# A change to a kernel

A Trainium2 kernel in raw Bass. Each change is traced through the code before it is run; then its result is given, and at the end why.

## The inputs

From the reference program:

~~~python
D_MODEL = 1024
BATCH = 1
SEQ = 512
DEPTH = 1
HEAD_DIM = 64
MOBA_HEADS = D_MODEL // (2 * HEAD_DIM)
DIFF_HEADS = D_MODEL // (4 * HEAD_DIM)
MOBA_WIDTH = MOBA_HEADS * HEAD_DIM
DIFF_QK_WIDTH = DIFF_HEADS * 2 * HEAD_DIM
DIFF_V_DIM = 2 * HEAD_DIM
DIFF_WIDTH = DIFF_HEADS * DIFF_V_DIM
MIX_WIDTH = MOBA_WIDTH + DIFF_WIDTH
IN_PROJ_WIDTH = 3 * MOBA_WIDTH + 2 * DIFF_QK_WIDTH + DIFF_WIDTH
MOBA_BLOCK = 256
MOBA_TOPK = 3
MOBA_QCHUNK = 32
DENSE_QBLOCK = 128
FFN_HIDDEN = ((8 * D_MODEL + 3 * 256 - 1) // (3 * 256)) * 256
ROPE_THETA = 10000.0
RMS_EPS = 1e-6
kernel_name = "hymba_moba_diffattn_swiglu"
_drawn_inputs = setup_inputs
def setup_inputs(seed: int = 0) -> dict:
    key = jax.random.key(seed)
    ks = jax.random.split(key, 17)
    f32 = jnp.float32
    def nrm(k, shape, scale):
        return jax.random.normal(k, shape, f32) * scale
    def gain(k, shape):
        return 1.0 + 0.02 * jax.random.normal(k, shape, f32)
    L = DEPTH
    return {
        "x": jax.random.normal(ks[0], (BATCH, SEQ, D_MODEL), f32),
        "attn_norm": gain(ks[1], (L, D_MODEL)),
        "w_in": nrm(ks[2], (L, D_MODEL, IN_PROJ_WIDTH), D_MODEL ** -0.5),
        "moba_q_norm": gain(ks[3], (L, HEAD_DIM)),
        "moba_k_norm": gain(ks[4], (L, HEAD_DIM)),
        "diff_q_norm": gain(ks[5], (L, HEAD_DIM)),
        "diff_k_norm": gain(ks[6], (L, HEAD_DIM)),
        "lambda_q1": nrm(ks[7], (L, HEAD_DIM), 0.1),
        "lambda_k1": nrm(ks[8], (L, HEAD_DIM), 0.1),
        "lambda_q2": nrm(ks[9], (L, HEAD_DIM), 0.1),
        "lambda_k2": nrm(ks[10], (L, HEAD_DIM), 0.1),
        "diff_subln": gain(ks[11], (L, DIFF_V_DIM)),
        "w_out": nrm(ks[12], (L, MIX_WIDTH, D_MODEL), MIX_WIDTH ** -0.5),
        "ffn_norm": gain(ks[13], (L, D_MODEL)),
        "w_gate": nrm(ks[14], (L, D_MODEL, FFN_HIDDEN), D_MODEL ** -0.5),
        "w_up": nrm(ks[15], (L, D_MODEL, FFN_HIDDEN), D_MODEL ** -0.5),
        "w_down": nrm(ks[16], (L, FFN_HIDDEN, D_MODEL), FFN_HIDDEN ** -0.5),
    }
def setup_inputs(seed=0):
    import zlib
    import numpy as np
    out = dict(_drawn_inputs(seed))
    spreads = {}
    factors = {'attn_norm': 2.757,
     'moba_q_norm': 8.0,
     'moba_k_norm': 8.0,
     'diff_q_norm': 4.857,
     'diff_k_norm': 4.754,
     'lambda_k1': 2.926,
     'lambda_q2': 7.528,
     'lambda_k2': 8.0,
     'diff_subln': 4.741,
     'ffn_norm': 4.152}
    for name, (base, spread) in spreads.items():
        noise = np.random.default_rng([zlib.crc32(name.encode()), seed]).standard_normal(out[name].shape)
        drawn = base * np.exp(spread * noise) if base else spread * noise
        out[name] = __import__('jax').numpy.asarray(drawn.astype(out[name].dtype))
    for name, factor in factors.items():
        out[name] = (out[name] * factor).astype(out[name].dtype)
    return out
~~~

## The kernel

This version passes the check below. Parts that the changes do not touch are left out, as marked.

~~~python
from contextlib import ExitStack
import concourse.bass as bass
from concourse import mybir
ALU = mybir.AluOpType
ACT = mybir.ActivationFunctionType
AX = mybir.AxisListType
F32 = mybir.dt.float32
F32R = mybir.dt.float32r
U32 = mybir.dt.uint32
P = 128
SEQ = 512
D = 1024
FFN = 2816
HEAD = 64
EPS = 1e-6
BLOCK = 256
TT = SEQ // P
KT = D // P
PAIRS = 8
MOBA_PAIRS = 4
FT = FFN // P
LAMBDA_INIT = 0.8 - 0.6 * 1.0
Q_GAIN, K_GAIN = KT, KT + PAIRS
RSQRT_OPS = 9
# ... lines 25 to 30 stand in the diff
def score_at(qt):
    return 2 * P if qt == 0 else 0
OUT_BANKS = ((0, 1, 7, 2), (4, 5, 6, 3))
G_OUT = 3 * PAIRS
G_FFN = G_OUT + KT
# ... lines 36 to 38 left out
HALF = SEQ // 2
KTH = KT // 2
SLOTS = 4
assert FT % 2 == 0
assert SEQ // BLOCK == 2, "MoBA is causal attention for two blocks only"
# ... lines 44 to 54 left out
PLACE = {q: n for n, q in enumerate(ORDER)}
PRODUCTS = len(ORDER)
AGAIN = SLOTS
FIRST = ((4, 0, 0), (4, 1, 1), (5, 0, 2), (5, 1, 3), (2, 0, 0), (2, 1, 1), (3, 0, 2), (3, 1, 3))
SUM_ORDER = [(u, n) for u in range(1, UNITS) for n in (1, 2, 3, 4)]
SUM_AT = {s: n + 1 for n, s in enumerate(SUM_ORDER)}
# ... lines 61 to 74 left out
def build(nc, x, wt, vec, gain2, lams, ident_in, mask_in, cos_in, sin_in, out):
    with ExitStack() as ctx:
        cursor = [16512]
        def place(name, shape, dt, at=None):
            n = 4
            for s in shape[1:]:
                n *= s
            if at is None:
                at = cursor[0]
                cursor[0] += n
            return nc.alloc_sbuf_tensor_at(name, shape, dt, offset=at), at
        def sem(name):
            return ctx.enter_context(nc.semaphore(name))
        X, _ = place("residual", [P, TT, D], F32)
        RAW, _ = place("w_raw", [P, 4, D], F32)
        WH, at_wh = place("w_hi", [P, 4, D], F32R)
        WL, at_wl = place("w_lo", [P, 4, D], F32R)
        ident, _ = place("ident", [P, P], F32)
        mask, _ = place("mask", [P, P], F32)
        cosT, at_cos = place("cos", [P, SEQ], F32)
        sinT, _ = place("sin", [P, SEQ], F32)
        small, _ = place("small", [P, 256], F32)
        QG, at_tmp = place("q_gained", [P, SEQ], F32)
        QR, _ = place("q_rotated", [P, SEQ], F32)
        QS, _ = place("q_roped", [P, SEQ], F32)
        KG, _ = place("k_gained", [P, SEQ], F32)
        KR, _ = place("k_rotated", [P, SEQ], F32)
        KS, _ = place("k_roped", [P, SEQ], F32)
        VT, _ = place("v_by_dim", [P, SEQ], F32)
        C1, _ = place("q1_kept", [P, SEQ], F32, at_tmp)
        V3, _ = place("q167_kept", [P, SEQ], F32, at_tmp + 2048)
        V2A, _ = place("q16_kept_0", [P, SEQ], F32, at_tmp + 2 * 2048)
        G0, _ = place("gate_first", [P, SEQ], F32, at_tmp + 3 * 2048)
        T1, _ = place("w_sum_1", [P, D], F32, at_tmp + 4 * 2048)
        U1, _ = place("up_second", [P, SEQ], F32, at_tmp + 6 * 2048)
        WO, _ = place("w_out_parts", [P, 2, D], F32R, at_tmp)
        KB = 1024
# ... lines 112 to 114 left out
        SC, _ = place("h2_sum_parts", [P, 5, 2, KTH, HALF], F32R, r0 + SHIFT)
        LATE = [place(f"down_raw_{n}", [P, D], F32, r0 + (4 * n if n < 5 else 34) * KB)[0] for n in range(6)]
        SN, _ = place("hidden_sums", [P, UNITS, HALF], F32, r0 + 22 * KB)
        RAW1, _ = place("w_raw_odd", [P, 4, D], F32, r0 + 40 * KB + SHIFT)
        G1, _ = place("gate_second", [P, SEQ], F32, r0 + 56 * KB + SHIFT)
        U0, _ = place("up_first", [P, SEQ], F32, r0 + 58 * KB + SHIFT)
        V2B, _ = place("q16_kept_1", [P, SEQ], F32, r0 + 60 * KB + SHIFT)
        HID, _ = place("hidden", [P, FT, SEQ], F32, r0 + 62 * KB + SHIFT)
        A1, _ = place("h2_first_parts", [P, 2, KT, HALF], F32R, r0 + 106 * KB + SHIFT)
        AR, _ = place("hidden_parts", [P, SLOTS, 2, SEQ], F32R, r0 + 106 * KB + 512)
        T2, _ = place("w_sum_2", [P, D], F32, at_cos)
        V2 = (V2A, V2B)
        r2 = r1 + 32 * KB
        VF, _ = place("v_turned", [P, TT, P], F32, r2)
        QF, _ = place("q_ready", [P, SEQ], F32, r2 + 8 * KB)
# ... lines 130 to 136 stand in the diff
        HN2, _ = place("h2_normed", [P, TT, D], F32, r2)
        JUNK2, _ = place("squares2", [P, D], F32, r2 + 16 * KB)
        G2, _ = place("ffn_gain", [P, D], F32, r2 + 20 * KB)
        r3 = r2 + 24 * KB
        H2R, _ = place("h2_by_dim", [P, KT, SEQ], F32, r3)
        SR, _ = place("h2_sums", [P, 4, KTH, HALF], F32, r2 + 2 * KB + SHIFT)
        PT, _ = place("probsT", [P, 2, TT, SEQ], F32, r3)
        JUNK, _ = place("squares", [P, 2, D], F32, r3 + 16 * KB)
        PR0, _ = place("probs_0", [P, 2, SEQ], F32, at_wh + 3 * 4 * D)
        PR1, _ = place("probs_1", [P, 2, SEQ], F32, at_wl + 3 * 4 * D)
        PR = (PR0, PR1)
        VEC = small[:, 0:28]
        IND = small[:, 26:28]
        NA = small[:, 32:48]
        NY = small[:, 64:80]
        NZ = small[:, 80:96]
        RQ = small[:, 96:104]
        SUM = small[:, 104:112]
        RS = small[:, 112:120]
        MX = small[:, 120:128]
        NB = small[:, 128:136]
        SS = small[:, 136:140]
        SO = small[:, 140:144]
# ... lines 160 to 164 left out
        EX = small[:, 160:176]
        EO = small[:, 176:180]
        XR = small[:, 180:184]
        ps = ctx.enter_context(nc.psum_tensor("ps", [P, 8, SEQ], F32))
# ... lines 169 to 196 left out
        qk_newton = sem("qk_newton_step")
        o_newton = sem("o_newton_step")
        h2_newton = sem("h2_newton_step")
        ex_ready = sem("eps_scaled")
# ... lines 201 to 219 left out
        msr_s = sem("mean_square_rows")
        msr_ev = sem("mean_square_rows_evacuated")
        rq_s = sem("q_scale_ready")
        kbc_s = sem("k_rstd_spread_ready")
# ... lines 224 to 236 left out
        pt_ev = sem("probsT_ready")
        pv_s = sem("heads_out")
# ... lines 239 to 241 left out
        mh_s, ml_s = sem("mixed_hi_ready"), sem("mixed_lo_ready")
# ... lines 243 to 255 left out
        def from_(t, n):
            return not isinstance(t, int) or t >= n
        def turned(t, qt, a, moba):
            if moba:
                return t * 8 + (2 * qt + a + 1)
# ... lines 261 to 266 stand in the diff
            return (RAW, RAW1)[u % 2][:, ROLES.index(role)]
        def unit_raw_wait(engine, u, role):
            n = ROLES.index(role)
            if u % 2:
                engine.wait_ge(raw1_in[n], 16 * (u // 2 + 1))
# ... lines 272 to 292 left out
        def hidden_block(rows, tokens, first, count):
            f = 2 * first + rows
            qs = slice(tokens * HALF, (tokens + 1) * HALF)
            return HID[:, f:f + 2 * count - 1:2, qs]
        def hidden_source(q, c):
# ... lines 298 to 300 left out
            rows, tokens = {"P1": (0, 0), "P2": (1, 0), "P7": (0, 1), "P4": (1, 1)}[q]
            return hidden_block(rows, tokens, 2 * c, m)
        def hidden_part(s, part):
            m = chunk_pairs(s % CHUNKS)
            return AR[:, s % SLOTS, part, 0:m * HALF].rearrange("p (f q) -> p f q", q=HALF)
# ... lines 306 to 320 left out
        def _(sp):
# ... lines 322 to 325 left out
            def rotate(dst, src, evac, pool, done, p):
# ... lines 327 to 329 left out
                for b in range(4):
                    sp.dma_start(dst[32 * b:32 * b + 32], src[32 * (b ^ 1):32 * (b ^ 1) + 32]).then_inc(done, 16)
# ... lines 332 to 383 left out
            for u in range(UNITS):
                for role in ROLES:
                    unit_load(u, role)
                if u == 0:
                    sp.wait_ge(o_turn, PAIRS - MOBA_PAIRS)
# ... lines 389 to 392 left out
            for n, (tt, half, added) in enumerate(((0, 0, 1), (1, 0, 1), (0, 1, 2), (1, 1, 2), (2, 1, 3), (3, 1, 3),
                                                   (2, 0, 4), (3, 0, 5))):
                sp.wait_ge(y_add, added)
                sp.dma_start(out[tt, :, half * SEQ:(half + 1) * SEQ],
                             X[:, tt, half * SEQ:(half + 1) * SEQ]).then_inc(stored, 16)
# ... lines 398 to 415 left out
        def _(act):
            def split_hi(slot, loads):
                act.wait_ge(raw_in[slot], loads * 16)
                nc.scalar.activation(WH[:, slot], RAW[:, slot], ACT.Copy).then_inc(w_hi, 1)
# ... lines 420 to 423 left out
            def out_hi(g):
                if g == RING3:
# ... lines 426 to 428 left out
                    nc.scalar.activation(WO[:, 0], RAW[:, 3], ACT.Copy).then_inc(w_hi, 1)
                else:
# ... lines 431 to 433 left out
                    nc.scalar.activation(H1[:, k:k + 2, 0], RAW[:, g % 4].rearrange("p (k n) -> p k n", k=2),
                                         ACT.Copy).then_inc(w_hi, 1)
            def product_hi(n):
# ... lines 437 to 447 left out
                nc.scalar.activation(WH[:, n % SLOTS], product_source(n), ACT.Copy).then_inc(c_hi, 1)
            def evacuate(p, j, bank, SQ, G, ev, col, evs, o_used):
                act.wait_ge(w_used, p * 3 + (j + 1))
                if from_(p, 1):
                    act.wait_ge(ms_s, p)
                if o_used:
                    act.wait_ge(o_sq, p - (MOBA_PAIRS + 1))
                nc.scalar.activation(SQ[:], ps[:, bank], ACT.Square).then_inc(ev, 1)
                if from_(p, 1):
                    act.wait_ge(evs, p * 3)
                nc.scalar.activation(G[:], ps[:, bank], ACT.Copy, scale=VEC[:, bass.ds(p + col, 1)]).then_inc(ev, 1)
            def q_evac(p, o_used):
                evacuate(p, 0, 0, SQQ, QG, q_ev, Q_GAIN, q_step, o_used)
            def k_evac(p, o_used):
                evacuate(p, 1, 1, SQK, KG, k_ev, K_GAIN, k_step, o_used)
            def v_evac(p):
                act.wait_ge(w_used, p * 3 + 3)
                if from_(p, 1):
                    act.wait_ge(v_turn, p)
                nc.scalar.activation(VT[:], ps[:, 0], ACT.Copy).then_inc(v_ev, 1)
            def mean_square_copy(p):
# ... lines 469 to 476 stand in the diff
                    W = (qt + 1) * P
                    at = score_at(qt)
                    for a in range(2):
                        i = 2 * qt + a
                        if qt >= 2:
                            act.wait_ge(pt_s, turned(t, qt - 2, a, moba))
                        elif from_(t, 1):
                            moba_before = t - 1 < MOBA_PAIRS if isinstance(t, int) else moba
                            act.wait_ge(pt_s, turned(t - 1, qt + 2, a, moba_before))
                        nc.scalar.activation(PR[qt % 2][:, a, 0:W], ps[:, 2 + a, at:at + W], ACT.Exp,
                                             bias=NB[:, i:i + 1], scale=RQ[:, i:i + 1],
                                             accum_out=SUM[:, i:i + 1]).then_inc(ex_s, 1)
            def pt_copy(t, qt, moba):
                for a in maps(moba):
                    act.wait_ge(pt_s, turned(t, max(qt, 1) if moba else qt, a, moba))
                    if from_(t, 1):
                        act.wait_ge(pv_s, t)
                    bank, at = 4 + (a if moba else qt % 2), turned_at(qt, moba)
                    nc.scalar.activation(PT[:, a, 0:qt + 1, qt * P:(qt + 1) * P],
                                         ps[:, bank, at:at + (qt + 1) * P].rearrange("p (k q) -> p k q", q=P),
                                         ACT.Copy).then_inc(pt_ev, 1)
            def o_squares(t):
                act.wait_ge(pv_s, t + 1)
                act.wait_ge(ms_s, min(t + 2, PAIRS) if isinstance(t, int) else t + 2)
                for qt in range(TT):
                    qs = slice(qt * P, (qt + 1) * P)
                    ins = nc.scalar.activation(SQQ[:, qs], ps[:, 6, qs], ACT.Square, accum_out=SO[:, qt:qt + 1])
                ins.then_inc(o_sq, 1)
            def mix_hi(t, moba):
                if moba:
                    act.wait_ge(pv_s, t + 1)
                    nc.scalar.activation(MIX[:, t, 0], ps[:, 6], ACT.Copy).then_inc(mh_s, 1)
                else:
                    act.wait_ge(o_turn, t - (MOBA_PAIRS - 1))
                    nc.scalar.activation(MIX[:, t, 0], ps[:, 6], ACT.Copy, scale=SUBG).then_inc(mh_s, 1)
# ... lines 512 to 516 left out
            act.dma_start(ident[:], ident_in).then_inc(ident_in_s, 16)
# ... lines 518 to 522 left out
            for k in range(KT):
                act.wait_ge(x_turned, k + 1)
                nc.scalar.activation(H1[:, k, 0], ps[:, k], ACT.Copy, scale=VEC[:, k:k + 1]).then_inc(hh, 1)
# ... lines 526 to 550 left out
            mix_hi(0, True)
            with act.Fori(1, MOBA_PAIRS) as t:
# ... lines 553 to 566 left out
                mix_hi(t, True)
# ... lines 568 to 581 left out
            with act.Fori(MOBA_PAIRS + 1, PAIRS - 1) as t:
                project_hi(t + 1, 2)
                exps(t, 0, False)
                o_squares(t - 1)
                exps(t, 1, False)
                pt_copy(t, 0, False)
                pt_copy(t, 1, False)
                q_evac(t + 1, True)
                project_hi(t + 1, 3)
                pt_copy(t, 2, False)
                exps(t, 2, False)
                mix_hi(t - 1, False)
                k_evac(t + 1, True)
                pt_copy(t, 3, False)
                project_hi(t + 1, 4)
                mean_square_copy(t + 1)
                v_evac(t + 1)
            project_hi(8, 2)
            exps(7, 0, False)
            o_squares(6)
# ... lines 602 to 607 left out
            mix_hi(6, False)
# ... lines 609 to 613 left out
            mix_hi(PAIRS - 1, False)
            for n in range(SLOTS):
                product_hi(n)
            def h2_raw(tt):
                act.wait_ge(h2_turned, tt + 1)
                nc.scalar.activation(H2R[:, :, tt * P:(tt + 1) * P],
                                     ps[:, 0:2].rearrange("p b (k q) -> p (b k) q", q=P),
                                     ACT.Copy).then_inc(h2r_s, 1)
            def first_hi(tt):
                act.wait_ge(h2r_s, tt + 1)
                qs = slice(tt * P, (tt + 1) * P)
                nc.scalar.activation(A1[:, 0, :, qs], H2R[:, :, qs], ACT.Copy).then_inc(a1_hi, 1)
            def second_hi(tt):
                act.wait_ge(h2r_s, tt + 1)
                qs, qr = slice((tt - 2) * P, (tt - 1) * P), slice(tt * P, (tt + 1) * P)
                nc.scalar.activation(SC[:, 3:5, 0, :, qs], H2R[:, :, qr].rearrange("p (b k) q -> p b k q", b=2),
                                     ACT.Copy).then_inc(a2_hi, 1)
            def sum_hi(i, source, ready, n):
                act.wait_ge(ready, n)
                nc.scalar.activation(SC[:, i, 0], source, ACT.Copy).then_inc(sc_hi, 1)
            def keep_q1(u):
# ... lines 635 to 637 left out
                nc.scalar.activation(C1[:], ps[:, bank("Q1", u)], ACT.Copy).then_inc(c1_s, 1)
            def keep_q16(u):
# ... lines 640 to 642 left out
                nc.scalar.activation(V2[u % 2][:], ps[:, bank("Q6", u)], ACT.Copy).then_inc(v2_s, 1)
            def keep_q167(u):
# ... lines 645 to 647 left out
                nc.scalar.activation(V3[:], ps[:, bank("Q7", u)], ACT.Copy).then_inc(v3_s, 1)
# ... lines 649 to 658 left out
            def down_hi(s):
# ... lines 660 to 667 left out
                nc.scalar.activation(WH[:, n % SLOTS, 0:chunk_pairs(c) * SEQ], down_source(q, c),
                                     ACT.Copy).then_inc(c_hi, 1)
            def hidden_hi(s):
# ... lines 671 to 686 left out
                nc.scalar.activation(hidden_part(s, 0), hidden_source(q, c), ACT.Copy).then_inc(ah_s, 1)
# ... lines 688 to 710 left out
            for n, (q, u) in enumerate(ORDER):
# ... lines 712 to 734 left out
        def _(dve):
            def step(ins, chain, n):
                ins.then_inc(chain, 1)
                dve.wait_ge(chain, n)
            def rsqrt(src, n, scale, chain, turn, eps=None):
                a, y, z = (v[:, 0:n] for v in (NA, NY, NZ))
                at = turn * RSQRT_OPS
# ... lines 742 to 751 stand in the diff
                step(nc.vector.tensor_tensor(z, y, y, ALU.mult), chain, at + 3)
                step(nc.vector.scalar_tensor_tensor(out=z, in0=z, scalar=-0.5 * CUBIC, in1=a, op0=ALU.mult,
                                                    op1=ALU.mult), chain, at + 4)
                step(nc.vector.scalar_tensor_tensor(out=y, in0=z, scalar=1.5 * CUBIC, in1=y, op0=ALU.add,
                                                    op1=ALU.mult), chain, at + 5)
                step(nc.vector.scalar_tensor_tensor(out=z, in0=y, scalar=1.0 / CUBIC ** 2, in1=y, op0=ALU.mult,
                                                    op1=ALU.mult), chain, at + 6)
                step(nc.vector.tensor_tensor(z, z, a, ALU.mult), chain, at + 7)
                step(nc.vector.scalar_tensor_tensor(out=z, in0=z, scalar=-10.0 / 3.0, in1=z, op0=ALU.add,
                                                    op1=ALU.mult), chain, at + 8)
                step(nc.vector.scalar_tensor_tensor(out=y, in0=z, scalar=5.0, in1=y, op0=ALU.add, op1=ALU.mult),
                     chain, at + 9)
                return y
# ... lines 765 to 777 left out
                                            H1[:, k:k + 2, 0].bitcast(F32), ALU.subtract).then_inc(w_lo, 1)
            def product_lo(n):
                dve.wait_ge(c_hi, n + 1)
                nc.vector.tensor_tensor(WL[:, n % SLOTS], product_source(n), WH[:, n % SLOTS].bitcast(F32),
                                        ALU.subtract).then_inc(c_lo, 1)
# ... lines 783 to 798 stand in the diff
                nc.vector.tensor_tensor(S[:], G[:], cosT[:], ALU.mult).then_inc(step, 1)
            def rope_sin(p, R, S, ready, rot, step):
                dve.wait_ge(rot, p * 64 + 64)
                nc.vector.tensor_tensor(R[:], R[:], sinT[:], ALU.mult).then_inc(step, 1)
                dve.wait_ge(step, p * 3 + 2)
                nc.vector.tensor_tensor(ready[:], S[:], R[:], ALU.add).then_inc(step, 1)
            def q_rope(p):
                if from_(p, 1):
# ... lines 807 to 813 left out
            def v_scale(t):
                dve.wait_ge(v_turn, t + 1)
                if from_(t, 1):
# ... lines 817 to 819 left out
                nc.vector.tensor_tensor(VF[:], ps[:, 7].rearrange("p (t d) -> p t d", t=TT),
                                        XR.unsqueeze(2).broadcast_to([P, TT, P]), ALU.mult).then_inc(vf_s, 1)
            def k_norm(p):
                dve.wait_ge(kb_s, p + 1)
                dve.wait_ge(k_step, p * 3 + 3)
                if from_(p, 1):
                    dve.wait_ge(sc_s, p * NV)
                nc.vector.tensor_tensor(KF[:], KS[:], ps[:, 7], ALU.mult).then_inc(kn_s, 1)
            def maxima(t, v):
                n = t * NV + (v + 1)
                first, blocks = VISITS[v][0], len(VISITS[v])
                i = slice(2 * first, 2 * (first + blocks))
                at = P if v == 0 else first * P
                diagonal = ps[:, 2:4, at:at + blocks * P].rearrange("p a (b k) -> p a b k", b=blocks)
                dve.wait_ge(sc_s, n)
                nc.vector.tensor_tensor(diagonal, diagonal,
                                        mask[:].unsqueeze(1).unsqueeze(1).broadcast_to([P, 2, blocks, P]),
                                        ALU.add).then_inc(masked, 1)
                dve.wait_ge(masked, n)
                for qt in VISITS[v]:
                    s0 = score_at(qt)
                    ins = nc.vector.tensor_reduce(MX[:, 2 * qt:2 * qt + 2], ps[:, 2:4, s0:s0 + (qt + 1) * P], AX.X,
                                                  ALU.max)
                ins.then_inc(mx_s, 1)
                dve.wait_ge(mx_s, n)
                dve.wait_ge(rq_s, t + 1)
                nc.vector.scalar_tensor_tensor(out=NB[:, i], in0=MX[:, i], scalar=-1.0, in1=RQ[:, i], op0=ALU.mult,
                                               op1=ALU.mult).then_inc(nb_s, 1)
            def norm(t, v, moba):
# ... lines 849 to 853 left out
                if not moba:
                    nc.vector.scalar_tensor_tensor(out=NL[:, first:first + blocks], in0=SUM[:, i:last:2], scalar=MLAM,
                                                   in1=RS[:, i + 1:last:2], op0=ALU.mult,
                                                   op1=ALU.mult).then_inc(lr_s, 1)
                    dve.wait_ge(lr_s, t * NV + (v + 1 - NV * MOBA_PAIRS))
                for qt in VISITS[v]:
                    W = (qt + 1) * P
                    p0, p1 = PR[qt % 2][:, 0, 0:W], PR[qt % 2][:, 1, 0:W]
                    if moba:
                        nc.vector.tensor_scalar(p0, p0, RS[:, 2 * qt:2 * qt + 1], None, ALU.mult).then_inc(pn_s, 1)
                        nc.vector.tensor_scalar(p1, p1, RS[:, 2 * qt + 1:2 * qt + 2], None,
                                                ALU.mult).then_inc(pn_s, 1)
                    else:
                        nc.vector.scalar_tensor_tensor(out=p0, in0=p1, scalar=NL[:, qt:qt + 1], in1=p0, op0=ALU.mult,
                                                       op1=ALU.add).then_inc(pn_s, 1)
                if not moba and v == NV - 1:
                    sums = SUM.rearrange("p (t a) -> p t a", a=2)[:, :, 0]
                    nc.vector.scalar_tensor_tensor(out=EO, in0=sums, scalar=EPS, in1=sums, op0=ALU.mult,
                                                   op1=ALU.mult).then_inc(eo_s, 1)
            def o_norm(t):
                dve.wait_ge(o_sq, t - (MOBA_PAIRS - 1))
                dve.wait_ge(eo_s, t - (MOBA_PAIRS - 1))
                y = rsqrt(SO, TT, 1.0 / P, o_newton, t - MOBA_PAIRS, EO)
                nc.vector.tensor_tensor(ON[:], ps[:, 6].rearrange("p (t d) -> p t d", t=TT), y.unsqueeze(2).broadcast_to([P, TT, P]),
                                        ALU.mult).then_inc(on_s, 1)
            def mix_lo(t, moba):
                dve.wait_ge(mh_s, t + 1)
                if moba:
                    nc.vector.tensor_tensor(MIX[:, t, 1], ps[:, 6], MIX[:, t, 0].bitcast(F32),
                                            ALU.subtract).then_inc(ml_s, 1)
                else:
                    nc.vector.scalar_tensor_tensor(out=MIX[:, t, 1], in0=ps[:, 6], scalar=SUBG,
                                                   in1=MIX[:, t, 0].bitcast(F32), op0=ALU.mult,
                                                   op1=ALU.subtract).then_inc(ml_s, 1)
            dve.wait_ge(x_in[1], 16)
            nc.vector.scalar_tensor_tensor(out=JUNK[:, 1], in0=X[:, 1], scalar=1.0, in1=X[:, 1], op0=ALU.mult,
                                           op1=ALU.mult, accum_out=SS[:, 1:2]).then_inc(x_sq_dve, 1)
            project_lo(0, 0)
            dve.wait_ge(small_in, 16)
            for k in range(KT):
                dve.wait_ge(hh, k + 1)
                nc.vector.scalar_tensor_tensor(out=H1[:, k, 1], in0=ps[:, k], scalar=VEC[:, k:k + 1],
                                               in1=H1[:, k, 0].bitcast(F32), op0=ALU.mult,
                                               op1=ALU.subtract).then_inc(hl, 1)
            project_lo(0, 1)
            project_lo(0, 2)
# ... lines 900 to 908 stand in the diff
                step(nc.vector.tensor_tensor(LAM0[:, 2 * j * HEAD:(2 * j + 1) * HEAD],
                                             LAM0[:, 2 * j * HEAD:(2 * j + 1) * HEAD],
                                             LAM0[:, (2 * j + 1) * HEAD:(2 * j + 2) * HEAD], ALU.mult),
                     lam_step, j + 1)
                nc.vector.tensor_reduce(LP[:, j:j + 1], LAM0[:, 2 * j * HEAD:(2 * j + 1) * HEAD], AX.X,
                                        ALU.add).then_inc(lam_dot, 1)
            nc.vector.tensor_scalar(SUBG, VEC[:, 24:25], 1.0 - LAMBDA_INIT, None, ALU.mult)
            dve.wait_ge(lam_exp, 1)
            step(nc.vector.tensor_tensor(MLAM, LP[:, 3:4], LP[:, 2:3], ALU.subtract), lam_step, 3)
# ... lines 918 to 942 left out
            mix_lo(0, True)
            with dve.Fori(1, MOBA_PAIRS) as t:
# ... lines 945 to 959 left out
                mix_lo(t, True)
# ... lines 961 to 975 left out
            with dve.Fori(MOBA_PAIRS + 1, PAIRS - 1) as t:
                maxima(t, 0)
                project_lo(t + 1, 2)
                v_scale(t)
                norm(t, 0, False)
                maxima(t, 1)
                o_norm(t - 1)
                norm(t, 1, False)
                maxima(t, 2)
                project_lo(t + 1, 3)
                norm(t, 2, False)
                mix_lo(t - 1, False)
                q_rope(t + 1)
                k_rope_cos(t + 1)
                project_lo(t + 1, 4)
                scales(t + 1)
                k_rope_sin(t + 1)
                k_norm(t + 1)
            maxima(7, 0)
# ... lines 995 to 1002 left out
            mix_lo(6, False)
# ... lines 1004 to 1009 left out
            mix_lo(PAIRS - 1, False)
            def add_residual(half, tt):
                dve.wait_ge(wo_s, TT * half + tt + 1)
                at = (slice(None), tt, slice(half * SEQ, (half + 1) * SEQ))
                nc.vector.tensor_tensor(X[at], ps[:, OUT_BANKS[half][tt]], X[at], ALU.add).then_inc(res, 1)
            def first_lo(tt):
                dve.wait_ge(a1_hi, tt + 1)
                qs = slice(tt * P, (tt + 1) * P)
                nc.vector.tensor_tensor(A1[:, 1, :, qs], H2R[:, :, qs], A1[:, 0, :, qs].bitcast(F32),
                                        ALU.subtract).then_inc(a1_lo, 1)
            def second_lo(tt):
                dve.wait_ge(a2_hi, tt - 1)
                qs, qr = slice((tt - 2) * P, (tt - 1) * P), slice(tt * P, (tt + 1) * P)
                nc.vector.tensor_tensor(SC[:, 3:5, 1, :, qs], H2R[:, :, qr].rearrange("p (b k) q -> p b k q", b=2),
                                        SC[:, 3:5, 0, :, qs].bitcast(F32), ALU.subtract).then_inc(a2_lo, 1)
            def sums(tt):
                dve.wait_ge(h2r_s, tt + 1)
                first, second = slice((tt - 2) * P, (tt - 1) * P), slice(tt * P, (tt + 1) * P)
# ... lines 1028 to 1035 left out
            def sum_3():
                dve.wait_ge(ss2_s, 2)
                nc.vector.tensor_tensor(SR[:, 3], H2R[:, KTH:KT, 0:HALF], SR[:, 1], ALU.add).then_inc(ss4_s, 1)
# ... lines 1039 to 1074 left out
            def hidden_second(u):
                dve.wait_ge(sg1_s, u + 1)
                dve.wait_ge(u1_s, u)
                nc.vector.tensor_tensor(HID[:, 2 * u:2 * u + 2, HALF:SEQ], G1[:].rearrange("p (f q) -> p f q", f=2),
                                        U1[:].rearrange("p (f q) -> p f q", f=2), ALU.mult).then_inc(hid_s, 1)
            def up_and_hidden_first(u):
# ... lines 1081 to 1085 left out
                nc.vector.tensor_tensor(HID[:, 2 * u:2 * u + 2, 0:HALF], G0[:].rearrange("p (f q) -> p f q", f=2),
                                        U0[:].rearrange("p (f q) -> p f q", f=2), ALU.mult).then_inc(hid_s, 1)
            def hidden_whole(n, G, sg, qs):
                dve.wait_ge(sg, 1)
                dve.wait_ge(c_used, n)
                nc.vector.tensor_tensor(HID[:, 0:2, qs], G[:].rearrange("p (f q) -> p f q", f=2),
                                        ps[:, FIRST[n - 1][0]].rearrange("p (f q) -> p f q", f=2),
                                        ALU.mult).then_inc(hid_s, 1)
# ... lines 1094 to 1126 left out
            def fold(q, tokens, half, banks, op, added):
                dve.wait_ge(c_used, done(PRODUCTS + step_at(q, CHUNKS - 1)))
                at = (slice(None), slice(2 * tokens, 2 * tokens + 2), slice(half * SEQ, (half + 1) * SEQ))
                if op == ALU.add:
                    nc.vector.tensor_tensor(X[at], X[at], ps[:, banks:banks + 2], ALU.add).then_inc(added, 1)
                else:
                    nc.vector.tensor_tensor(X[at], X[at], ps[:, banks:banks + 2], ALU.subtract).then_inc(added, 1)
# ... lines 1134 to 1140 left out
            for tt in range(TT):
# ... lines 1142 to 1148 left out
                nc.vector.scalar_tensor_tensor(out=HN2[:, tt], in0=X[:, tt], scalar=y, in1=G2[:], op0=ALU.mult,
                                               op1=ALU.mult).then_inc(hn, 1)
# ... lines 1151 to 1229 left out
            for t in range(2):
                dve.wait_ge(y_done, t + 1)
                at = (slice(None), 2 + t, slice(0, SEQ))
                nc.vector.tensor_tensor(X[at], ps[:, 6 + t], X[at], ALU.add).then_inc(y_add, 1)
        @block.tensor
        def _(pe):
            def product(dst, lh, ll, rh, rl, start, stop):
                nc.tensor.matmul(dst, lh, rh, start=start, stop=False, skip_group_check=True)
                nc.tensor.matmul(dst, lh, rl, start=False, stop=False, skip_group_check=True)
                return nc.tensor.matmul(dst, ll, rh, start=False, stop=stop, skip_group_check=True)
            def project(p, n):
                j, k = divmod(n, KT)
                if k == 0:
                    pe.wait_ge(w_hi, p * 3 + (j + 1))
                    pe.wait_ge(w_lo, p * 3 + (j + 1))
                    if j == 0 and from_(p, 1):
                        pe.wait_ge(v_ev, p)
                    if j == 1 and from_(p, 1):
                        pe.wait_ge(k_ev, p * 2)
                    if j == 2:
                        pe.wait_ge(q_ev, p * 2 + 2)
                if j == 0 and not from_(p, 1):
                    pe.wait_ge(hh, k + 1)
                    pe.wait_ge(hl, k + 1)
                w = slice(k * P, (k + 1) * P)
# ... lines 1255 to 1276 stand in the diff
                ins.then_inc(kb_s, 1)
            def turn_v(t):
                pe.wait_ge(v_ev, t + 1)
                pe.wait_ge(kn_s, t + 1)
                for tt in range(TT):
                    ins = nc.tensor.transpose(ps[:, 7, tt * P:(tt + 1) * P], VT[:, tt * P:(tt + 1) * P], ident[:])
                ins.then_inc(v_turn, 1)
            def scores(t, v):
# ... lines 1285 to 1288 left out
                if from_(t, 1) or v >= 1:
                    pe.wait_ge(ex_s, t * 8 + 2 * first)
                rows = (slice(0, HEAD), slice(HEAD, P))
                for qt in VISITS[v]:
                    W = (qt + 1) * P
                    at = score_at(qt)
                    for a in range(2):
# ... lines 1296 to 1302 stand in the diff
                    if moba and qt == 1:
                        if from_(t, 1):
                            pe.wait_ge(pt_ev, n - 4)
                    elif from_(t, 1) or qt >= 1:
# ... lines 1307 to 1312 stand in the diff
            def heads_out(t, part, moba):
                if part == 0:
                    pe.wait_ge(pt_ev, turned(t, TT - 1, 1 if moba else 0, moba))
                    pe.wait_ge(vf_s, t + 1)
                    if from_(t, 1):
                        pe.wait_ge(ml_s, t)
                if moba:
                    for kt in (2 * part, 2 * part + 1):
                        qs = slice(kt * P, SEQ)
                        for a in range(2):
                            rows = slice(a * HEAD, (a + 1) * HEAD)
                            ins = nc.tensor.matmul(ps[rows, 6, qs], VF[:, kt, rows], PT[:, a, kt, qs], start=kt == 0,
                                                   stop=kt == TT - 1, skip_group_check=True)
                else:
                    for qt in ((0, 1, 2), (3,))[part]:
                        qs = slice(qt * P, (qt + 1) * P)
                        for kt in range(qt + 1):
                            ins = nc.tensor.matmul(ps[:, 6, qs], PT[:, 0, kt, qs], VF[:, kt], start=kt == 0,
                                                   stop=kt == qt, skip_group_check=True)
                if part == 1:
                    ins.then_inc(pv_s, 1)
            def turn_o(t):
                pe.wait_ge(on_s, t - (MOBA_PAIRS - 1))
                for qt in range(TT):
                    ins = nc.tensor.transpose(ps[:, 6, qt * P:(qt + 1) * P], ON[:, qt], ident[:])
                ins.then_inc(o_turn, 1)
            def w_out(half, tt, k):
                cs = slice((k % 2) * SEQ, (k % 2 + 1) * SEQ)
                g = G_OUT + KT // 2 * half + k // 2
                if half == 1:
# ... lines 1343 to 1348 left out
                pe.wait_ge(ml_s, k + 1)
                qs = slice(tt * P, (tt + 1) * P)
                ins = product(ps[:, OUT_BANKS[half][tt]], MIX[:, k, 0, qs], MIX[:, k, 1, qs], wh, wl, k == 0, k == KT - 1)
                if (half, tt, k) == (0, TT - 1, KT - 3):
                    ins.then_inc(ring_used, 1)
                if k == KT - 1:
                    ins.then_inc(wo_s, 1)
            pe.wait_ge(ident_in_s, 16)
            for n in range(WARM):
                nc.tensor.matmul(ps[:, 0, 0:P], ident[:], ident[:], start=True, stop=True)
            for tt in range(TT):
                pe.wait_ge(x_in[tt], 16)
                for k in range(KT):
                    ins = nc.tensor.transpose(ps[:, k, tt * P:(tt + 1) * P], X[:, tt, k * P:(k + 1) * P], ident[:])
                    if tt == TT - 1:
                        ins.then_inc(x_turned, 1)
            for n in range(12):
                project(0, n)
# ... lines 1367 to 1372 stand in the diff
            mean_squares(0)
            for n in range(19, 24):
                project(0, n)
            def filler(p):
# ... lines 1377 to 1401 left out
            scores(0, 1)
            turn_p(0, 0, True)
            turn_p(0, 1, True)
            fill(5)
# ... lines 1406 to 1412 stand in the diff
            fill(4)
            spread_k(1)
            heads_out(0, 0, True)
            heads_out(0, 1, True)
            scores(1, 0)
            turn_v(1)
            with pe.Fori(1, MOBA_PAIRS) as t:
                fill = filler(t + 1)
                fill(6)
                scores(t, 1)
                turn_p(t, 0, True)
                turn_p(t, 1, True)
                fill(5)
# ... lines 1426 to 1432 stand in the diff
                fill(4)
                spread_k(t + 1)
                heads_out(t, 0, True)
                heads_out(t, 1, True)
# ... lines 1437 to 1440 left out
            scores(4, 1)
            turn_p(4, 0, False)
            turn_p(4, 1, False)
            fill(5)
# ... lines 1445 to 1451 stand in the diff
            fill(4)
            spread_k(5)
            heads_out(4, 0, False)
            heads_out(4, 1, False)
            scores(5, 0)
            turn_v(5)
            with pe.Fori(MOBA_PAIRS + 1, PAIRS - 1) as t:
# ... lines 1459 to 1461 left out
                turn_p(t, 0, False)
                turn_p(t, 1, False)
                fill(5)
                scores(t, 2)
# ... lines 1466 to 1472 stand in the diff
                fill(4)
                spread_k(t + 1)
                heads_out(t, 0, False)
                heads_out(t, 1, False)
# ... lines 1477 to 1481 left out
            turn_p(7, 0, False)
            turn_p(7, 1, False)
            fill(5)
            scores(7, 2)
            turn_p(7, 2, False)
            turn_o(6)
            fill(6)
            turn_p(7, 3, False)
# ... lines 1490 to 1502 left out
            def turn_h2(tt):
# ... lines 1504 to 1508 left out
                for k in range(KT):
                    ins = nc.tensor.transpose(ps[:, k // 4, (k % 4) * P:(k % 4 + 1) * P], HN2[:, tt, k * P:(k + 1) * P],
                                              ident[:])
                ins.then_inc(h2_turned, 1)
# ... lines 1513 to 1519 left out
            def first_product(i):
                bank, half, slot = FIRST[i]
# ... lines 1522 to 1527 left out
                for f in range(2):
# ... lines 1529 to 1532 left out
                    for k in range(KTH):
# ... lines 1534 to 1538 left out
                        ins = product(ps[:, bank, f * HALF:(f + 1) * HALF], WH[:, slot, w], WL[:, slot, w], rh, rl,
                                      half == 0 and f == 0 and k == 0, k == KTH - 1)
                ins.then_inc(c_used, 1)
            def gate_product(n):
# ... lines 1543 to 1566 left out
                for f in range(2):
                    for k in range(KTH):
# ... lines 1569 to 1575 left out
                        ins = product(ps[:, bank(q, u), f * HALF:(f + 1) * HALF], WH[:, n % SLOTS, w],
                                      WL[:, n % SLOTS, w], rh, rl,
                                      q in ("Q1", "Q2", "Q5") and f == 0 and k == 0, k == KTH - 1)
                ins.then_inc(c_used, 1)
# ... lines 1580 to 1595 left out
            for s in range(STEPS - TAIL):
# ... lines 1597 to 1606 left out
                for pair in range(chunk_pairs(s % CHUNKS)):
                    for t in range(2):
                        ins = down(s, pair, t)
                ins.then_inc(c_used, 1)
            for s in range(STEPS - TAIL, STEPS):
                down_ready(s)
            for t in range(2):
                for s in range(STEPS - TAIL, STEPS):
                    for pair in range(chunk_pairs(s % CHUNKS)):
                        ins = down(s, pair, t)
                ins.then_inc(y_done, 1)
# ... lines 1618 to 1670 left out
~~~

## The check

Each version is built for the chip and then run in the instruction-level simulator with its race detector on. The run must end, and the outputs must be finite and agree with the reference within bounds. A version can fail by a data race, a semaphore race, a deadlock, NaN or inf, wrong values, a read of memory that it has not written, or a refusal by the build. The simulator fills memory that was never written with NaN and refuses most reads of bytes that still belong to an earlier tile.

## Change 1, to the kernel above

~~~diff
--- before.py
+++ after.py
@@ -25,6 +25,7 @@
 CUBIC = 3.0 / 8.0
 RSQRT_MAGIC = 0x5F3759DF
 MASKED = -(2.0 ** 127)
+MS_ROWS = 97
 WARM = 4
 VISITS = ((0, 1), (2,), (3,))
 NV = len(VISITS)
@@ -130,7 +131,7 @@
         KF, _ = place("k_ready", [P, SEQ], F32, r2 + 10 * KB)
         SQQ, _ = place("q_squared", [P, SEQ], F32, r2 + 16 * KB)
         SQK, _ = place("k_squared", [P, SEQ], F32, r2 + 18 * KB)
-        MSR, _ = place("mean_square_rows", [P, SEQ], F32, r2 + 2 * KB)
+        MSR, _ = place("mean_square_rows", [P, 2, HALF], F32, r2 + 2 * KB)
         KBC, _ = place("k_rstd_spread", [P, TT, 2, HEAD], F32, r2 + 20 * KB)
         ON, _ = place("o_normed", [P, TT, P], F32, r2 + 22 * KB)
         LAM0, _ = place("lambda_in", [P, 4 * HEAD], F32, r2 + 22 * KB)
@@ -261,6 +262,8 @@
             return t * 4 + (4 * MOBA_PAIRS + qt + 1)
         def turned_at(qt, moba):
             return 3 * P if moba and qt == 0 else 0
+        def mean_square_banks(p):
+            return slice(4, 8, 3) if from_(p, MOBA_PAIRS + 2) else slice(6, 8)
         def maps(moba):
             return range(2) if moba else range(1)
         def unit_raw(u, role):
@@ -469,8 +472,8 @@
                 act.wait_ge(msr_s, p + 1)
                 if from_(p, 1):
                     act.wait_ge(ms_s, p)
-                rows = HEAD + 2
-                nc.scalar.activation(MSR[0:rows], ps[0:rows, 7], ACT.Copy).then_inc(msr_ev, 1)
+                nc.scalar.activation(MSR[0:MS_ROWS], ps[0:MS_ROWS, mean_square_banks(p), 0:HALF],
+                                     ACT.Copy).then_inc(msr_ev, 1)
             def exps(t, v, moba):
                 act.wait_ge(nb_s, t * NV + (v + 1))
                 for qt in VISITS[v]:
@@ -742,10 +745,7 @@
                 if eps is None:
                     step(nc.vector.tensor_scalar(a, src, scale, EPS, ALU.mult, ALU.add), chain, at + 1)
                 else:
-                    out, e = a, eps
-                    if n == 16:
-                        out, e = (v.rearrange("p (s c) -> p s c", c=2) for v in (a, eps))
-                    step(nc.vector.scalar_tensor_tensor(out=out, in0=src, scalar=scale, in1=e, op0=ALU.mult,
+                    step(nc.vector.scalar_tensor_tensor(out=a, in0=src, scalar=scale, in1=eps, op0=ALU.mult,
                                                         op1=ALU.add), chain, at + 1)
                 step(nc.vector.tensor_scalar(y.bitcast(U32), a.bitcast(U32), -0.5, float(RSQRT_MAGIC),
                                              ALU.mult, ALU.add), chain, at + 2)
@@ -783,16 +783,19 @@
             def scales(p):
                 dve.wait_ge(ms_s, p + 1)
                 if not from_(p, 1):
-                    dve.wait_ge(ex_ready, 1)
-                means = ps[:, 7].rearrange("p (s c) -> p s c", c=HEAD)[:, :, 0:2]
-                y = rsqrt(means, 16, 1.0, qk_newton, p, EX)
+                    dve.wait_ge(ex_ready, 2)
+                y = rsqrt(ps[:, 7, 0:SEQ:32], 16, 1.0, qk_newton, p, EX)
                 if from_(p, 1):
                     dve.wait_ge(kb_s, p)
-                y = y.rearrange("p (t j a) -> p t j a", t=TT, j=2)
-                nc.vector.tensor_copy(KBC[:], y[:, :, 1].unsqueeze(3).broadcast_to([P, TT, 2, HEAD])).then_inc(kbc_s, 1)
+                y = y.rearrange("p (g j f) -> p g j f", g=TT, j=2)
+                for half in range(2):
+                    spread = y[:, :, 1, half].rearrange("p (a j) -> p j a", a=2)
+                    nc.vector.tensor_copy(KBC[:, 2 * half:2 * half + 2],
+                                          spread.unsqueeze(3).broadcast_to([P, 2, 2, HEAD])).then_inc(kbc_s, 1)
                 if from_(p, 1):
                     dve.wait_ge(ex_s, p * 8)
-                nc.vector.tensor_scalar(RQ.rearrange("p (t a) -> p t a", a=2), y[:, :, 0], HEAD ** -0.5, None,
+                nc.vector.tensor_scalar(RQ.rearrange("p (f j a) -> p a j f", f=2, j=2),
+                                        y[:, :, 0].rearrange("p (a j) f -> p a j f", a=2), HEAD ** -0.5, None,
                                         ALU.mult).then_inc(rq_s, 1)
             def rope_cos(p, G, S, ev, step):
                 dve.wait_ge(ev, p * 2 + 2)
@@ -900,9 +903,10 @@
             dve.wait_ge(x_sq, 3)
             dve.wait_ge(x_sq_dve, 1)
             y = rsqrt(SS, TT, 1.0 / D, x_newton, 0)
-            nc.vector.tensor_scalar(EX.rearrange("p (t c) -> p t c", t=TT),
-                                    NA[:, 0:TT].unsqueeze(2).broadcast_to([P, TT, 4]), EPS, None,
-                                    ALU.mult).then_inc(ex_ready, 1)
+            for half in range(2):
+                nc.vector.tensor_scalar(EX.rearrange("p (a j s f) -> p f a j s", a=2, j=2, s=2)[:, half],
+                                        NA[:, 2 * half:2 * half + 2].unsqueeze(1).unsqueeze(3).broadcast_to([P, 2, 2, 2]),
+                                        EPS, None, ALU.mult).then_inc(ex_ready, 1)
             nc.vector.tensor_copy(XR, y).then_inc(xr_s, 1)
             dve.wait_ge(misc_in, 32)
             for j in range(2):
@@ -1255,22 +1259,32 @@
                 ins = product(ps[:, j % 2], WH[:, j, w], WL[:, j, w], H1[:, k, 0], H1[:, k, 1], k == 0, k == KT - 1)
                 if k == KT - 1:
                     ins.then_inc(w_used, 1)
-            def mean_square_rows(p):
+            def squares_ready(p):
                 pe.wait_ge(k_ev, p * 2 + 1)
                 if from_(p, 1):
                     pe.wait_ge(vf_s, p)
-                for at, SQ in ((slice(0, 2), SQQ), (slice(HEAD, HEAD + 2), SQK)):
-                    ins = nc.tensor.matmul(ps[at, 7], IND, SQ[:], start=True, stop=True, skip_group_check=True)
+                if not from_(p, MOBA_PAIRS + 2) and from_(p, 2):
+                    pe.wait_ge(ml_s, p - 1)
+            def mean_square_rows(p):
+                banks = (mean_square_banks(p).start, 7)
+                for half in range(2):
+                    for n, SQ in enumerate((SQQ, SQK)):
+                        at = 32 * (2 * n + half)
+                        for a in range(2):
+                            rows = slice(a * HEAD, (a + 1) * HEAD)
+                            ins = nc.tensor.matmul(ps[at:at + 1, banks[a], 0:HALF], IND[rows, a:a + 1],
+                                                   SQ[rows, half * HALF:(half + 1) * HALF], start=True, stop=True,
+                                                   skip_group_check=True)
                 ins.then_inc(msr_s, 1)
             def mean_squares(p):
                 pe.wait_ge(msr_ev, p + 1)
-                rows = HEAD + 2
-                for tt in range(TT):
-                    ins = nc.tensor.transpose(ps[:, 7, tt * P:tt * P + rows], MSR[0:rows, tt * P:(tt + 1) * P],
-                                              ident[0:rows, 0:rows])
+                for n in range(TT):
+                    ins = nc.tensor.transpose(ps[:, 7, n * P:n * P + MS_ROWS],
+                                              MSR[0:MS_ROWS, n // 2, n % 2 * P:(n % 2 + 1) * P],
+                                              ident[0:MS_ROWS, 0:MS_ROWS])
                 ins.then_inc(ms_s, 1)
             def spread_k(p):
-                pe.wait_ge(kbc_s, p + 1)
+                pe.wait_ge(kbc_s, p * 2 + 2)
                 for tt in range(TT):
                     ins = nc.tensor.transpose(ps[:, 7, tt * P:(tt + 1) * P],
                                               KBC[:, tt].rearrange("p a e -> p (a e)"), ident[:])
@@ -1296,7 +1310,7 @@
                         ins = nc.tensor.matmul(ps[:, 2 + a, at:at + W], QF[rows[a], qt * P:W], KF[rows[a], 0:W],
                                                start=True, stop=True, skip_group_check=True)
                 ins.then_inc(sc_s, 1)
-            def turn_p(t, qt, moba):
+            def turn_p(t, qt, moba, squares_of=None):
                 for a in maps(moba):
                     n = turned(t, qt, a, moba)
                     pe.wait_ge(pn_s, n)
@@ -1307,6 +1321,8 @@
                         pe.wait_ge(pt_ev, n - 2)
                     bank, at = 4 + (a if moba else qt % 2), turned_at(qt, moba)
                     for kt in range(qt + 1):
+                        if squares_of is not None and (a, kt) == (maps(moba)[-1], qt):
+                            squares_ready(squares_of)
                         ins = nc.tensor.transpose(ps[:, bank, at + kt * P:at + (kt + 1) * P],
                                                   PR[qt % 2][:, a, kt * P:(kt + 1) * P], ident[:])
                     ins.then_inc(pt_s, 1)
@@ -1367,6 +1383,7 @@
             pe.wait_ge(hl, KT)
             for n in range(12, 17):
                 project(0, n)
+            squares_ready(0)
             mean_square_rows(0)
             for n in range(17, 19):
                 project(0, n)
@@ -1406,7 +1423,7 @@
             scores(0, 2)
             turn_p(0, 2, True)
             fill(5)
-            turn_p(0, 3, True)
+            turn_p(0, 3, True, 1)
             mean_square_rows(1)
             fill(3)
             mean_squares(1)
@@ -1426,7 +1443,7 @@
                 scores(t, 2)
                 turn_p(t, 2, True)
                 fill(6)
-                turn_p(t, 3, True)
+                turn_p(t, 3, True, t + 1)
                 mean_square_rows(t + 1)
                 fill(3)
                 mean_squares(t + 1)
@@ -1445,7 +1462,7 @@
             scores(4, 2)
             turn_p(4, 2, False)
             fill(6)
-            turn_p(4, 3, False)
+            turn_p(4, 3, False, 5)
             mean_square_rows(5)
             fill(3)
             mean_squares(5)
@@ -1466,7 +1483,7 @@
                 turn_p(t, 2, False)
                 turn_o(t - 1)
                 fill(6)
-                turn_p(t, 3, False)
+                turn_p(t, 3, False, t + 1)
                 mean_square_rows(t + 1)
                 fill(3)
                 mean_squares(t + 1)
~~~

### Trace

1. The hunks in order.
- `MS_ROWS = 97` is new.
- `MSR` becomes `[P, 2, HALF]`, the same 2048 bytes at the same offset.
- `mean_square_banks(p)` is new: banks 4 and 7 (`slice(4, 8, 3)`) or banks 6 and 7 (`slice(6, 8)`).
- `mean_square_copy` reads 97 rows of two banks, columns 0:256.
- `rsqrt` loses its 16-wide rearrangement.
- `scales` waits for `ex_ready` 2, reads `ps[:, 7, 0:SEQ:32]`, writes `KBC` with two copies (two `kbc_s` increments) and permutes `RQ`.
- `EX` is written in two instructions, with two `ex_ready` increments.
- `squares_ready` is split out of `mean_square_rows`. It waits on `k_ev`, `vf_s` and sometimes `ml_s`. `mean_square_rows` now issues eight one-row matmuls.
- `mean_squares` transposes 97 rows four times. `spread_k` waits for `p * 2 + 2`.
- `turn_p` takes `squares_of` and calls `squares_ready` before its last transpose. The call sites pass 1, t+1, 5 and t+1.

2. Layout of the means. `at = 32 * (2 * n + half)` gives rows 0 (Q, half 0), 64 (K, half 0), 32 (Q, half 1) and 96 (K, half 1). Head a goes to `banks[a]`, so `MSR[row, a, col]` holds token half*256+col. Transpose n takes a = n//2 and token block j = n%2, and puts row r in column n*128+r. The last column is 3*128+96 = 480, inside 512. The strided read takes element i = 4n+2s+f with n = 2a+j and s = 0 for Q, 1 for K. All 16 columns 0, 32, ..., 480 are written.

3. `EX` index: `(a j s f)` is 8a+4j+2s+f, which equals 4n+2s+f. Its source is `NA[2*half + j]`, and tt = 2f+j. Check a=1, j=0, f=1: elements 9 and 11 take NA[2], the token block 256..383. Closed.

4. `KBC`: `y[:, :, 1, half]` has g = 2a+j, turned into (j, a), and lands in `KBC[:, 2*half + j, a]`. This is the old [tt, a] order. `RQ` as `(f j a)` is 2*(2f+j)+a = 2tt+a, and its input is permuted to (a, j, f) as well. Each operand has three free dims. `kbc_s` reaches 2 after p=0 and 2p+2 after p, which `spread_k` asks for. `ex_ready` reaches 2 before `scales(0)` passes. Closed.

5. Are the other rows of the 97 ever written? The opening transposes `ps[:, k, tt * P:(tt + 1) * P]` for k in 0..7 and tt in 0..3 fill all eight banks on all partitions with x. The unused rows are old finite data, and they land in columns that the stride skips. Closed.

6. Are the one-row matmuls legal? K is 64 with start partitions 0 or 64, and the outputs start at 0, 32, 64 and 96. The two row tiles could run together. The Trainium skill (PSUM page) says that TensorE writes from different row tiles of one tiling mode into one bank × quadrant collide. Here a=0 writes `banks[0]` and a=1 writes bank 7, so row tile and bank always go together. Closed by `banks[a]`.

7. Which banks does each call choose? `from_(t, n)` is `return not isinstance(t, int) or t >= n`.
- p=0 and p=1 are ints: 0 >= 6 and 1 >= 6 are false, so banks 6, 7.
- p=5 is an int, so banks 6, 7.
- In `pe.Fori(MOBA_PAIRS + 1, PAIRS - 1)`, p = t+1 is 6 or 7 and symbolic, so banks 4, 7.
- In `pe.Fori(1, MOBA_PAIRS)`, p = t+1 is 2, 3 or 4 and also symbolic. `from_` returns True, so again banks 4, 7, although 2 >= 6 is false.
The same helper makes `not from_(p, MOBA_PAIRS + 2)` False there, so the `ml_s` wait is absent in that loop too.

8. Bank 6 where it is chosen. For p=1 no head output has been written yet, since `heads_out(0, ...)` comes later on PE. For p=5, `squares_ready` waits for `ml_s` 4, so `mix_lo(3)` has finished reading bank 6, and it in turn waited for `mh_s` 4. Closed by `pe.wait_ge(ml_s, p - 1)`.

9. Bank 4 in the differential loop, p=6. `turn_p(5, 2, False)` used bank 4 + 2%2 = 4, and `turn_p(5, 3, False, 6)` uses bank 5. ACT runs `pt_copy(t, 2, False)`, later `k_evac(t + 1, True)`, then `pt_copy(t, 3, False)`. `k_ev >= 2p+1` comes from the Square in `k_evac(6)`, which follows the bank 4 copy on ACT, and ScalarE's queue is strict FIFO. `k_evac` is also followed by a G copy out of bank 1 only. Bank 4 is free. Closed.

10. Bank 4 in the MoBA loop, t=1, p=2. In `turn_p(1, 3, True, 2)` the bank is `4 + a`. For a=0 four transposes fill bank 4, columns 0:512, since `turned_at(3, True)` is 0; `pt_s` then rises to turned(1,3,0,True) = 8+7 = 15. For a=1 they fill bank 5, with `squares_ready(2)` before kt=3. The next PE instructions are `mean_square_rows(2)`: one-row matmuls into bank 4, rows 0, 64, 32 and 96, columns 0:256. Has ACT already copied bank 4 into `PT[:, 0, 0:4, 384:512]`?

11. The waits of `squares_ready(2)` between are `k_ev >= 5` and `vf_s >= 2`. No `pt_ev` wait for the qt=3 copy stands before `mean_square_rows`; those in `turn_p` guard earlier maps. `vf_s` 2 is raised by DVE's `v_scale(1)` and says nothing about the copy. Only `k_ev` 5 could help, if ACT ran `pt_copy(1, 3, True)` before `k_evac(2)`.

12. ACT's MoBA loop body is among the lines left out, so both orders are tested. If `pt_copy(1, 3, True)` preceded `k_evac(2)`, its a=1 part would wait for `pt_s` 16, which the last bank 5 transpose raises. That transpose now stands behind `squares_ready(2)`, hence behind `k_ev` 5, hence behind the same `pt_copy` on ACT: a cycle. So a version that gets past this point has `k_evac(2)` ahead of `pt_copy(1, 3)`, which is the order printed in the differential loop.

13. With that order, `k_ev` 5 rises at the Square. ACT then still has the `KG` copy from bank 1 before it reads bank 4, while PE needs only one transpose before it writes bank 4. Nothing orders the matmul writes against ACT's read `ps[:, 4, 0:512]`. The access is PE write against ACT read of the same bytes and the same bank × quadrants: a race and a possible bank collision. The probabilities in rows 0, 32, 64 and 96, columns 0:256, are also replaced by mean squares, which would give wrong MoBA outputs.

14. The two engines agree on the bank choice: `mean_square_copy(t + 1)` with a symbolic t+1 also reads banks 4 and 7. The means themselves are therefore right; the damage is to the turned probabilities. For p=1, the pre-loop bank 6 choice has no such clash, so the first failure is at t=1 in the MoBA loop.

15. Weighing. The layout, `EX`, `KBC`, `RQ` and the counts hold. The fault is that `from_` answers True for every loop variable, so p = 2..4 use bank 4 while the qt=3, a=0 probabilities are in it unread. The race detector should meet the unordered PE write and ACT read before the final values are compared. A deadlock would need the unseen ACT order of step 12; wrong values are the consequence behind the race. The forecast is a data race on PSUM bank 4.

Verdict before the run: it fails with a data race (chance of passing: 5 in 100).

### Result

The version failed with a data race.

~~~text
PsumBankConflict: PSUM bank conflict (core 0): Activation READ(ps) and the earlier PE WRITE(ps) both use PSUM bank 4, partitions 0-31, and nothing orders them: the earlier instruction is PE instruction #336 and engine Activation is only synchronized with PE instructions through #331.
Prior Instruction I-3626 :  PE Matmult out=[dt.float32@ps_set+2048:[[4096, 1], [1, 256]]] in=[dt.float32@q_squared_93_set:[[512, 64], [1, 256]], dt.float32@small_57_set+26:[[256, 64], [1, 1]]] start_tensor_calc=True stop_tensor_calc=True tile_size=(64, 32) tile_position=(0, 0) 
Current Instruction I-638 : ACT Activation wait:S[heads_out]>=R[Activation_Activation___fori_514_i_snap_517] out=[dt.float32@probsT_104_set+384:[[4096, 128], [512, 4], [1, 128]]] in=[dt.float32@ps_set+2048:[[4096, 128], [1, 512]], 0, 1, 0] func=ActivationFunctionType.Copy  update:S[probsT_ready]++1
~~~

## Trying a fix

Steps 7 and 10 to 13 hold the fault: `from_` is true for the MoBA loop's p, so PE's `q_squared` matmul (I-3626, #336) writes bank 4 before ACT's I-638 reads it for `probsT`; ACT knows PE only through #331. Bank 6 and its `ml_s` wait must cover symbolic p.

~~~diff
--- before.py
+++ after.py
@@ -264,5 +264,5 @@
             return 3 * P if moba and qt == 0 else 0
         def mean_square_banks(p):
-            return slice(4, 8, 3) if from_(p, MOBA_PAIRS + 2) else slice(6, 8)
+            return slice(6, 8)
         def maps(moba):
             return range(2) if moba else range(1)
@@ -1264,5 +1264,5 @@
                 if from_(p, 1):
                     pe.wait_ge(vf_s, p)
-                if not from_(p, MOBA_PAIRS + 2) and from_(p, 2):
+                if from_(p, 2):
                     pe.wait_ge(ml_s, p - 1)
             def mean_square_rows(p):
~~~

Every p from 2 on now waits for `mix_lo(p - 2)`, the last reader of bank 6, and `mean_squares` waits for `msr_ev` before `heads_out` reuses it. In the differential loop the new wait needs `mix_hi(t - 1)` and `norm(t, 2)`, both served by earlier PE work, so no cycle shows. Row tiles stay in separate banks. The left-out MoBA body of DVE, where `mix_lo(t, True)` likely comes last, and a hidden second fault are the remaining risks. Chance of passing: 86 in 100.

The patched version passed the check.

The pass confirms, in the simulator, that banks 6 and 7 serve every p, with the `ml_s` wait from p = 2 on, and that the layout survives; the patched version was not run on a chip. The patch cures the fault but gives up bank 4 for p = 6 and 7. The cause's "must cover symbolic p" is too wide: step 9 finds bank 4 free there, so only p = 2 to 4 needed it. The forecast's order in DVE's left-out MoBA body was a guess.

## Why change 1 failed

The deciding rule is that two engines' accesses to one bank and quadrant need an order between them; it is in the message and in the Trainium skill's PSUM page. Before the change the mean squares went only to bank 7, behind `pe.wait_ge(vf_s, p)`, so no turned probabilities shared their bank. A run on a chip could go wrong: the code lets the matmuls replace probabilities before they are copied, and an overlap in time is a collision.

The trace in hindsight. Steps 7, 10 and 11 decided it, and they hold. Step 12 argued over the left-out ACT loop body by cases. The message confirms that the copy is not ordered before the write; the cycle described for the other order was not run. Step 13's overwritten values were not seen either, since the checker stopped at the conflict. Step 9's finding for the differential loop was not tested to the end, as the patched version no longer uses bank 4 there. The patched version keeps the `EX`, `KBC`, `RQ` and 97-row layout of steps 2 to 5, which settles those doubts for the simulator.

To carry over. When a helper picks a PSUM bank from an index that may be a loop variable, evaluate it for every loop that calls it, and for each bank it yields find what orders the other engines' last accesses to that bank before the new write.
